# A change to a kernel

A Trainium2 kernel in Tile. Each change is traced through the code before it is run; then its result is given, and at the end why.

## The inputs

From the reference program:

~~~python
D_MODEL = 1024
BATCH = 1
SEQ = 512
DEPTH = 1
MIX_WIDTH = D_MODEL // 2
N_BRANCH = 4
EPS = 1e-6
RWKV_HEAD_DIM = 64
RWKV_HEADS = MIX_WIDTH // RWKV_HEAD_DIM
RWKV_DECAY_LORA = 64
RWKV_A_LORA = 64
RWKV_G_LORA = 128
RWKV_DECAY_SCALE = 0.6065306597
RWKV_GN_EPS = 64e-5
GLA_HEADS = 4
GLA_DK = MIX_WIDTH // 2
GLA_DV = MIX_WIDTH
GLA_GATE_LORA = 16
GLA_TAU = 16.0
GLA_CHUNK = 16
MLSTM_HEADS = 4
MLSTM_DQK = MIX_WIDTH // 2
MLSTM_DV = MIX_WIDTH
MLSTM_CONV = 4
MLSTM_CHUNK = 64
SSD_HEADS = 8
SSD_HEAD_DIM = MIX_WIDTH // SSD_HEADS
SSD_GROUPS = 2
SSD_HPG = SSD_HEADS // SSD_GROUPS
SSD_STATE = 128
SSD_CONV = 4
SSD_CHUNK = 128
SSD_CONV_DIM = MIX_WIDTH + 2 * SSD_GROUPS * SSD_STATE
D_FF = 2816
FFN_CONV = 3
RWKV_IN = 3 * MIX_WIDTH + RWKV_DECAY_LORA + RWKV_A_LORA + RWKV_G_LORA
GLA_IN = 2 * GLA_DK + 2 * GLA_DV + GLA_GATE_LORA
MLSTM_IN = 2 * MLSTM_DQK + 2 * MLSTM_DV + 2 * MLSTM_HEADS
SSD_IN = MIX_WIDTH + SSD_CONV_DIM + SSD_HEADS
GATE_IN = N_BRANCH * D_MODEL
~~~

The reference program's inputs, by name, type and shape:

~~~text
x: float32 [1, 512, 1024]
mix_norm_g: float32 [1, 1024]
w_in: float32 [1, 1024, 10528]
rwkv_mu: float32 [1, 1792]
rwkv_w0: float32 [1, 512]
rwkv_w_up: float32 [1, 64, 512]
rwkv_a0: float32 [1, 512]
rwkv_a_up: float32 [1, 64, 512]
rwkv_g_up: float32 [1, 128, 512]
rwkv_k_k: float32 [1, 512]
rwkv_k_a: float32 [1, 512]
rwkv_r_k: float32 [1, 8, 64]
rwkv_gn_g: float32 [1, 512]
rwkv_gn_b: float32 [1, 512]
gla_f_up: float32 [1, 16, 256]
gla_f_bias: float32 [1, 256]
gla_norm_g: float32 [1, 128]
mlstm_conv_w: float32 [1, 4, 512]
mlstm_conv_b: float32 [1, 512]
mlstm_i_bias: float32 [1, 4]
mlstm_f_bias: float32 [1, 4]
mlstm_norm_g: float32 [1, 512]
ssd_conv_w: float32 [1, 4, 1024]
ssd_conv_b: float32 [1, 1024]
ssd_dt_bias: float32 [1, 8]
ssd_a_log: float32 [1, 8]
ssd_d: float32 [1, 8]
ssd_norm_g: float32 [1, 512]
branch_proj: float32 [1, 4, 512, 1024]
w_out: float32 [1, 1024, 1024]
ffn_norm_g: float32 [1, 1024]
ffn_up: float32 [1, 1024, 5632]
ffn_conv_w: float32 [1, 3, 5632]
ffn_conv_b: float32 [1, 5632]
ffn_down: float32 [1, 2816, 1024]
final_norm_g: float32 [1024]
~~~

## The kernel

This version passes the check below. Parts that the changes do not touch are left out, as marked.

~~~python
from contextlib import ExitStack
import numpy as np
import concourse.bass as bass
import concourse.tile as tile
from concourse import mybir
from concourse._compat import with_exitstack
F32 = mybir.dt.float32
F32R = mybir.dt.float32r
AF = mybir.ActivationFunctionType
ALU = mybir.AluOpType
PSUM = bass.MemoryType.PSUM
DRAM = bass.MemoryType.DRAM
P = 128
T = 512
D = 1024
KD = D // P
MIX = 512
D_FF = 2816
NF = D_FF // P
EPS = 1e-6
GN_EPS = 64e-5
DECAY = 0.6065306597
FA, FB, FC, FD, FG = 0, 1792, 3344, 4888, 6432
HD = 64
C = 64
NCH = T // C
NB = T // P
TAPS = {}
PARTS = None
NW, NWG, NWR = 15, 24, 10
def _head_cols(base, hf, j):
    heads = (4 * hf + j, 4 * hf + 2 + j)
    return np.concatenate([base + h * HD + np.arange(HD) for h in heads])
def _perm():
    return np.concatenate([_head_cols(0, hf, j) for hf in range(2) for j in range(2)])
# ... lines 36 to 39 left out
    for hf in range(2):
# ... lines 41 to 60 left out
FM = _fm_order()
FM_NAMES = list(FM)
FM_AT = {n: i for i, n in enumerate(FM_NAMES)}
TM_COLS = {"gv": FB + 512, "sz": FD, "mv": FC + 512}
TM_AT = {n: 4 * i for i, n in enumerate(TM_COLS)}
_PF = [("mu", 14), ("w0", 4), ("a0", 4), ("kk", 4), ("ka", 4), ("rk", 4), ("gng", 4), ("gnb", 4),
       ("glb", 2), ("glg", 1), ("mcw", 16), ("mcb", 4), ("mng", 4), ("scw", 32), ("scb", 8), ("sng", 4),
       ("fcw", 132), ("fcb", 44), ("smb", 1), ("sma", 1)]
PF_AT, _n = {}, 0
for _name, _k in _PF:
    PF_AT[_name] = _n
    _n += _k
NPF = _n
def _consts():
    s = np.arange(P)[:, None]
    t = np.arange(P)[None, :]
    ident = (s == t).astype(np.float32)
    causal = (s <= t).astype(np.float32)
    bd32 = causal * (s // 32 == t // 32)
    s6, t6 = np.arange(P)[:, None] % 64, np.arange(64)[None, :]
    inc, st = (s6 <= t6).astype(np.float32), (s6 < t6).astype(np.float32)
    maskz = np.concatenate([inc, st, st, inc], axis=1)
    i2 = (s6 == t6).astype(np.float32)
    ob = np.stack([(np.arange(P) < 64), (np.arange(P) >= 64)], axis=1).astype(np.float32)
    return np.ascontiguousarray(np.concatenate([ident, causal, bd32, maskz, i2, ob], axis=1, dtype=np.float32))
_CW = [("ident", 128), ("causal", 128), ("bd32", 128), ("maskz", 256), ("i2", 64), ("ob", 2)]
# ... lines 87 to 90 left out
NC_ = _n
# ... lines 92 to 96 left out
    small = np.zeros((D, P), np.float32)
# ... lines 98 to 103 left out
    wo = f["w_out"][0].reshape(4, 2, P, 2, 512).transpose(3, 0, 2, 1, 4).reshape(8, P, D)
    up = f["ffn_up"][0].reshape(KD, P, 2, NF, P).transpose(3, 2, 1, 0, 4).reshape(2 * NF, P, D)
    dn = f["ffn_down"][0].reshape(NF // 2, 2, P, 2, 512).transpose(3, 0, 2, 1, 4).reshape(NF, P, D)
    pm = _perm()
# ... lines 108 to 116 left out
    rk = f["rwkv_r_k"][0].reshape(-1)
    pf = np.concatenate([
        np.stack(mus, 1), cols(f["rwkv_w0"][0][pm]), cols(f["rwkv_a0"][0][pm]), cols(f["rwkv_k_k"][0][pm]),
        cols(f["rwkv_k_a"][0][pm]), cols(rk[pm]), cols(f["rwkv_gn_g"][0]), cols(f["rwkv_gn_b"][0]),
        cols(f["gla_f_bias"][0]), cols(f["gla_norm_g"][0]),
        np.concatenate([cols(f["mlstm_conv_w"][0][k]) for k in range(4)], 1), cols(f["mlstm_conv_b"][0]), cols(f["mlstm_norm_g"][0]),
        np.concatenate([cols(f["ssd_conv_w"][0][k]) for k in range(4)], 1), cols(f["ssd_conv_b"][0]), cols(f["ssd_norm_g"][0]),
        np.concatenate([cols(f["ffn_conv_w"][0][k]) for k in range(3)], 1), cols(f["ffn_conv_b"][0]), smb, sma], axis=1)
    wau = np.concatenate([f["rwkv_w_up"][0][:, pm], f["rwkv_a_up"][0][:, pm]], axis=0)
    gup = f["rwkv_g_up"][0]
    fup = f["gla_f_up"][0]
# ... lines 128 to 132 left out
def kernel_body(ctx: ExitStack, tc: tile.TileContext, A, out):
    nc = tc.nc
    V, S, G, PE = nc.vector, nc.scalar, nc.gpsimd, nc.tensor
    def on(p):
        return PARTS is None or p in PARTS
    def tap(name, ap):
        if name in TAPS:
            nc.sync.dma_start(TAPS[name], ap)
    cp = ctx.enter_context(tc.tile_pool(name="cp", bufs=1))
    wp = ctx.enter_context(tc.tile_pool(name="wp", bufs=1))
    psd = ctx.enter_context(tc.tile_pool(name="psd", bufs=4, space=PSUM))
    psm = ctx.enter_context(tc.tile_pool(name="psm", bufs=4, space=PSUM))
    dr = ctx.enter_context(tc.tile_pool(name="dr", bufs=1, space=DRAM))
    def pd():
        return psd.tile([P, T], F32, tag="d", name="psd")
    def pm():
        return psm.tile([P, T], F32, tag="m", name="psm")
    cst = cp.tile([P, NC_], F32, name="cst")
    pf = cp.tile([P, NPF], F32, name="pf")
    K = {n: cst[:, a:b] for n, (a, b) in C_AT.items()}
    ident = K["ident"]
    def col(name, i=0, lo=0, hi=P):
        return pf[lo:hi, PF_AT[name] + i:PF_AT[name] + i + 1]
    def split_w(src):
        raw = wp.tile([P, D], F32, tag="raw", name="raw", bufs=2)
        nc.sync.dma_start(raw, src)
        parts = []
        for h in range(2):
            hi = wp.tile([P, 512], F32R, tag="hi", name="hi", bufs=3)
            lo = wp.tile([P, 512], F32R, tag="lo", name="lo", bufs=3)
            hs = slice(512 * h, 512 * h + 512)
            with tc.high_priority(400):
                S.copy(hi, raw[:, hs])
                V.tensor_tensor(lo, raw[:, hs], hi.bitcast(F32), op=ALU.subtract)
            parts.append((hi, lo))
        return parts
    def mm3(ps, lh, ll, rh, rl, first, last):
        PE.matmul(ps, lh, rh, start=first, stop=False)
        PE.matmul(ps, lh, rl, start=False, stop=False)
        PE.matmul(ps, ll, rh, start=False, stop=last)
    x_v = A["x"].rearrange("(b p) d -> p b d", p=P)
    mhalf = cp.tile([P, 32], F32, name="mhalf")
    V.memset(mhalf, -0.5)
    one = cp.tile([P, 1], F32, name="one")
    V.memset(one, 1.0)
    def rpow(dst, src, scale, eps):
        w = src.shape[-1]
        V.tensor_scalar(dst, src, scalar1=scale, scalar2=eps, op0=ALU.mult, op1=ALU.add)
        G.tensor_tensor(dst, dst, mhalf[0:dst.shape[0], 0:w], op=ALU.pow)
    def split_fm(hi, lo, ps):
        S.copy(hi, ps)
        V.tensor_tensor(lo, ps, hi.bitcast(F32), op=ALU.subtract)
    uh = cp.tile([P, KD, T], F32R, name="uh")
    ul = cp.tile([P, KD, T], F32R, name="ul")
    def norm_T(xt, gb, b, pool, dh, dl):
        sq = pool.tile([P, D], F32, tag="sq", name="sq", bufs=1)
        ss = pool.tile([P, 1], F32, tag="ss", name="ss", bufs=2)
        S.activation(sq, xt, AF.Square, accum_out=ss)
        rpow(ss, ss, 1.0 / D, EPS)
        un = pool.tile([P, D], F32, tag="un", name="un", bufs=2)
        V.scalar_tensor_tensor(un, xt, ss, gb, op0=ALU.mult, op1=ALU.mult)
        for q in range(2):
            ps = pm()
# ... lines 196 to 200 left out
    np_ = p0.enter_context(tc.tile_pool(name="np", bufs=1))
    xt = np_.tile([P, NB, D], F32, name="xt")
    nc.sync.dma_start(xt[:, 0], x_v[:, 0])
    g1 = np_.tile([P, D], F32, name="g1")
# ... lines 205 to 214 left out
    mx = ExitStack()
    mp = mx.enter_context(tc.tile_pool(name="mp", bufs=1))
    def fm(name):
        w = split_w(A["wfm"][FM_AT[name]])
        ps = pd()
        for k in range(KD):
            hi, lo = w[k // 4]
            ks = slice((k % 4) * P, (k % 4 + 1) * P)
            mm3(ps, hi[:, ks], lo[:, ks], uh[:, k], ul[:, k], k == 0, k == KD - 1)
        return ps
    def tm(name):
        pss = [pd() for _ in range(NB)]
        for q in range(4):
            w = split_w(A["wtm"][TM_AT[name] + q])
            for kk in range(2):
                hi, lo = w[kk]
                k = 2 * q + kk
                first, last = k == 0, k == KD - 1
                for b in range(NB):
                    bs = slice(b * P, (b + 1) * P)
                    PE.matmul(pss[b], uh[:, k, bs], hi, start=first, stop=False)
                    PE.matmul(pss[b], uh[:, k, bs], lo, start=False, stop=False)
                    PE.matmul(pss[b], ul[:, k, bs], hi, start=False, stop=last)
        return pss
    wpool = [mp, NW]
    def t2(pool=None):
        pl, n = pool or wpool
        return pl.tile([P, T], F32, tag="w", name="w", bufs=n)
    def resets(n):
        m = t2()
        G.memset(m, 1.0)
        G.memset(m[:, 0:T:n], 0.0)
        return m
    wau = mp.tile([P, 512], F32, name="wau")
    nc.scalar.dma_start(wau, A["wau"])
    gup = mp.tile([P, 512], F32, name="gup")
    nc.scalar.dma_start(gup, A["gup"])
    fup = mp.tile([16, 256], F32, name="fup")
    nc.scalar.dma_start(fup, A["fup"])
    dskip = mp.tile([P, 8], F32, name="dskip")
    nc.scalar.dma_start(dskip, A["gvec"][3 * D:3 * D + 8].partition_broadcast(P))
    V.tensor_scalar(dskip, dskip, scalar1=0.5, scalar2=None, op0=ALU.mult)
    omu = mp.tile([P, 14], F32, name="omu")
    V.tensor_scalar(omu, pf[:, PF_AT["mu"]:PF_AT["mu"] + 14], scalar1=-1.0, scalar2=1.0, op0=ALU.mult, op1=ALU.add)
    hwa = mp.tile([P, 8], F32, name="hwa")
    V.tensor_scalar(hwa, pf[:, PF_AT["w0"]:PF_AT["w0"] + 8], scalar1=0.5, scalar2=None, op0=ALU.mult)
    oka = mp.tile([P, 4], F32, name="oka")
    V.tensor_scalar(oka, pf[:, PF_AT["ka"]:PF_AT["ka"] + 4], scalar1=-1.0, scalar2=1.0, op0=ALU.mult, op1=ALU.add)
    hng = mp.tile([P, 5], F32, name="hng")
    V.tensor_scalar(hng[:, 0:1], col("glg"), scalar1=0.5, scalar2=None, op0=ALU.mult)
    V.tensor_scalar(hng[:, 1:5], pf[:, PF_AT["mng"]:PF_AT["mng"] + 4], scalar1=0.5, scalar2=None, op0=ALU.mult)
    rkb = mp.tile([P, 4, HD], F32, name="rkb")
    V.tensor_copy(rkb, pf[:, PF_AT["rk"]:PF_AT["rk"] + 4].unsqueeze(2).to_broadcast([P, 4, HD]))
    merged = [None] * KD
    def out_tiles(i):
        oh = mp.tile([P, 4, T], F32R, tag="oh", name=f"oh{i}", bufs=1)
        ol = mp.tile([P, 4, T], F32R, tag="ol", name=f"ol{i}", bufs=1)
        return oh, ol
    def emit_out(name, os_):
        oh, ol = out_tiles(name)
        for j in range(4):
            S.copy(oh[:, j], os_[j])
            G.tensor_tensor(ol[:, j], os_[j], oh[:, j].bitcast(F32), op=ALU.subtract)
        tap(name + "oh", oh.bitcast(F32))
        tap(name + "ol", ol.bitcast(F32))
        return oh, ol
    def branch(i, oh, ol, kind, mh=None, ml=None):
        w = None
        for j in range(KD):
            if j % 2 == 0:
                w = split_w(A["bp"][i * 4 + j // 2])
            pg = fm(f"gt{i * 8 + j}")
            th = t2()
            S.activation(th, pg, AF.Tanh, scale=0.5)
            ps = pd()
            bh, bl = w[j % 2]
            for k in range(4):
                cs = slice(k * P, (k + 1) * P)
                mm3(ps, bh[:, cs], bl[:, cs], oh[:, k], ol[:, k], k == 0, k == 3)
            if kind == "first":
                merged[j] = mp.tile([P, T], F32, tag="mg", name=f"mg{j}", bufs=KD)
                V.scalar_tensor_tensor(merged[j], th, 1.0, ps, op0=ALU.add, op1=ALU.mult)
            else:
                V.scalar_tensor_tensor(th, th, 1.0, ps, op0=ALU.add, op1=ALU.mult)
                if kind == "mid":
                    G.tensor_tensor(merged[j], merged[j], th, op=ALU.add)
                else:
                    G.tensor_tensor(th, merged[j], th, op=ALU.add)
                    S.copy(mh[:, j], th)
                    G.tensor_tensor(ml[:, j], th, mh[:, j].bitcast(F32), op=ALU.subtract)
    def shift(ps, mi):
        y = t2()
        S.activation(y, ps, AF.Identity, scale=omu[:, mi:mi + 1])
        V.scalar_tensor_tensor(y[:, 1:T], ps[:, 0:T - 1], col("mu", mi), y[:, 1:T], op0=ALU.mult, op1=ALU.add)
        return y
    def rwkv_lo():
        wa = mp.tile([P, T], F32, name="wa")
        ps = fm("wa")
        S.activation(wa, ps, AF.Identity, scale=omu[:, 0:1])
        V.scalar_tensor_tensor(wa[:, 1:T], ps[:, 0:T - 1], col("mu", 0), wa[:, 1:T], op0=ALU.mult, op1=ALU.add)
        S.activation(wa[0:64], wa[0:64], AF.Tanh)
        sg = mp.tile([P, T], F32, name="sg")
        ps = fm("gl")
        S.activation(sg, ps, AF.Identity, scale=omu[:, 1:2])
        V.scalar_tensor_tensor(sg[:, 1:T], ps[:, 0:T - 1], col("mu", 1), sg[:, 1:T], op0=ALU.mult, op1=ALU.add)
        S.activation(sg, sg, AF.Tanh, scale=0.5)
        V.tensor_scalar(sg, sg, scalar1=0.5, scalar2=0.5, op0=ALU.mult, op1=ALU.add)
        return wa, sg
    def rwkv_proj(hf):
        m0 = 2 + 6 * hf
        jt = lambda j: 2 * hf + j
        ks = [shift(fm(f"k{hf}{j}"), m0 + j) for j in range(2)]
        psn = pm()
        for j in range(2):
            sq = t2()
            S.activation(sq, ks[j], AF.Square, scale=col("kk", jt(j)))
            for b in range(NB):
                PE.matmul(psn[:, j * 8 + b:j * 8 + b + 5:4], sq[:, b * P:(b + 1) * P], K["ob"], start=True, stop=True)
        nn = mp.tile([P, 16], F32, tag="nn", name="nn", bufs=1)
        V.tensor_scalar(nn, psn[:, 0:16], scalar1=1e-24, scalar2=None, op0=ALU.max)
        G.tensor_tensor(nn, nn, mhalf[:, 0:16], op=ALU.pow)
        pst = pm()
        PE.transpose(pst[0:16, 0:P], nn, ident)
        nt = mp.tile([16, P], F32, tag="nt", name="nt", bufs=2)
        V.tensor_copy(nt, pst[0:16, 0:P])
        nd = dr.tile([2, 2, T], F32, name=f"nd{hf}")
        nc.sync.dma_start(nd.rearrange("j h (b t) -> (j h b) t", b=NB), nt)
        nb = [t2(), t2()]
        for j in range(2):
            for h2 in range(2):
                nc.sync.dma_start(nb[j][64 * h2:64 * h2 + 64], nd[j, h2, :].partition_broadcast(64))
        rs = [shift(fm(f"r{hf}{j}"), m0 + 2 + j) for j in range(2)]
        vs = []
        for j in range(2):
            ps = fm(f"v{hf}{j}")
            y = t2()
            S.activation(y, ps, AF.Identity, scale=omu[:, m0 + 4 + j:m0 + 5 + j])
            V.scalar_tensor_tensor(y[:, 1:T], ps[:, 0:T - 1], col("mu", m0 + 4 + j), y[:, 1:T], op0=ALU.mult, op1=ALU.add)
            vs.append(y)
        return ks, rs, vs, nb
    def rwkv_half(hf, wa, sg, os_, ks, rs, vs, nb):
        m0 = 2 + 6 * hf
        jt = lambda j: 2 * hf + j
        UV = [None] * NCH
        for pr in range(NCH // 2):
# ... lines 360 to 362 left out
            for par in range(2):
                c = 2 * pr + par
                UV[c] = rp.tile([P, 4, HD], F32, tag="uv", name=f"uv{hf}{c}", bufs=8)
                rr = slice(64 * par, 64 * par + 64)
                S.copy(UV[c][rr].rearrange("p a b -> p (a b)"), psv[rr, 0:256])
        bks, krs, rks = [], [], []
        Dk = rp.tile([P, 2, NCH], F32, tag="Dk", name="Dk", bufs=2)
        rs64 = resets(C)
        for j in range(2):
            jj = jt(j)
            js = slice(jj * P, (jj + 1) * P)
            psw = pm()
            PE.matmul(psw, wau[0:64, js], wa[0:64, :], start=True, stop=True)
            lw = t2()
            S.activation(lw, psw, AF.Tanh, scale=0.5, bias=hwa[:, jj:jj + 1])
            V.tensor_scalar(lw, lw, scalar1=-0.5 * DECAY, scalar2=-0.5 * DECAY, op0=ALU.mult, op1=ALU.add)
            cc = lw
            V.tensor_tensor_scan(cc, data0=rs64, data1=lw, initial=0.0, op0=ALU.mult, op1=ALU.add)
            E3 = t2()
# ... lines 382 to 384 left out
            S.activation(E2, cc, AF.Exp, scale=-1.0)
            psa = pm()
            PE.matmul(psa, wau[64:128, js], wa[64:128, :], start=True, stop=True)
            at = t2()
# ... lines 389 to 396 left out
            bk = rp.tile([P, NCH, P], F32, tag="b4", name="bk", bufs=3)
# ... lines 398 to 401 left out
            kr = rp.tile([P, NCH, 3, C], F32, tag="kr", name="kr", bufs=2)
# ... lines 403 to 415 left out
        for h2 in range(2):
            psb = pm()
            for j in range(2):
                PE.matmul(psb[64 * j:64 * j + 64, :], rkb[64 * h2:64 * h2 + 64, jt(j), :], rks[j][64 * h2:64 * h2 + 64, :], start=True, stop=True)
# ... lines 420 to 422 left out
        lr = dr.tile([64, 32, 64], F32, name=f"lr{hf}")
        zms, GA = [], [None] * NCH
        for pr in range(NCH // 2):
            zm = rp.tile([P, 2, 2, 384], F32, tag="zm", name=f"zm{hf}{pr}", bufs=4)
# ... lines 427 to 444 left out
            for par in range(2):
                c = 2 * pr + par
                a = 64 if par == 0 else 0
                cs = 4 * (par * 4 + pr)
                nc.sync.dma_start(lr[:, cs:cs + 4, :].rearrange("s (j x) t -> s j (x t)", j=2), zm[a:a + 64, par, :, 128:256])
                vr = slice(64 - a, 128 - a)
                psa = pm()
                GA[c] = rp.tile([P, 2, 2, HD], F32, tag="ga", name=f"ga{hf}{c}", bufs=8)
                for h2 in range(2):
                    orow = slice(64 - 64 * h2, 128 - 64 * h2)
                    for j in range(2):
                        o = 128 + 64 * h2
                        PE.matmul(psa[orow, j * HD:(j + 1) * HD], zm[vr, par, j, o:o + 64], UV[c][vr, 2 * h2 + j], start=True, stop=True)
                    S.copy(GA[c][orow, h2].rearrange("p a b -> p (a b)"), psa[orow, 0:128])
                    if c == 0:
                        G.memset(GA[c][64 * h2:64 * h2 + 64, h2], 0.0)
            zms.append(zm)
        Ls = rp.tile([P, 32, 32], F32, tag="b4", name="Ls", bufs=3)
        for i in range(2):
            nc.sync.dma_start(Ls[32 * i:32 * i + 32], lr[32 * i:32 * i + 32, :, 32 * i:32 * i + 32].rearrange("s u t -> u s t"))
        M = rp.tile([P, 32, 32], F32, tag="b4", name="Mi", bufs=3)
        Ls, M = Ls[0:64], M[0:64]
        Mf = M.rearrange("p a b -> p (a b)")
        tmpf = rp.tile([64, 256], F32, tag="Mt", name="Mt", bufs=1)
# ... lines 469 to 477 left out
        mnd = dr.tile([64, 32, 32], F32, name=f"mnd{hf}")
        mtd = dr.tile([64, 32, 32], F32, name=f"mtd{hf}")
        nc.sync.dma_start(mnd, M)
        nc.sync.dma_start(mtd, Ls)
        MT = rp.tile([P, 16, 64], F32, tag="MT", name="MT", bufs=1)
        MN = t2().rearrange("p (u t) -> p u t", u=16)
        G.memset(MT, 0.0)
        for par in range(2):
# ... lines 486 to 495 left out
        for par in range(2):
# ... lines 497 to 507 left out
        Yt = rp.tile([P, NCH, 2, HD], F32, tag="b4", name="Yt", bufs=3)
        for c in range(NCH):
            pr, par = c // 2, c % 2
            a = 64 if par == 0 else 0
            ur = slice(a, a + 64)
            zm, uv, ga = zms[pr], UV[c], GA[c]
            psx = pm()
            x4 = psx.rearrange("p (u t) -> p u t", t=HD)
            for h2 in range(2):
                for j in range(2):
                    PE.matmul(x4[ur, 2 * h2 + j], krs[j][:, c, 2 - 2 * h2], ga[:, h2, j], start=True, stop=True)
            xs = rp.tile([P, 256], F32, tag="xs", name="xs", bufs=2)
            V.tensor_scalar(xs[ur], psx[ur, 0:256], scalar1=-1.0, scalar2=None, op0=ALU.mult)
            for h2 in range(2):
                for j in range(2):
                    PE.matmul(x4[ur, 4 + 2 * h2 + j], MT[ur, pr * 4 + j * 2 + h2, :], xs[ur, (2 * h2 + j) * HD:(2 * h2 + j + 1) * HD], start=True, stop=True)
            V.tensor_copy(uv[ur].rearrange("p a b -> p (a b)"), psx[ur, 256:512])
            for h2 in range(2):
# ... lines 526 to 528 left out
                for j in range(2):
                    js = slice(j * HD, (j + 1) * HD)
                    lz = zm[:, par, j, 0:128] if h2 == 0 else zm[:, par, j, 256:384]
                    if c:
                        ri = krs[j][rr, c, 0:2] if h2 == 0 else krs[j][rr, c, 1:3]
                        PE.matmul(psy[:, js], ri.rearrange("p a b -> p (a b)"), ga[rr, h2, j], start=True, stop=False)
                    PE.matmul(psy[:, js], lz, uv[:, 2 * h2 + j], start=(c == 0), stop=True)
                if c < NCH - 1:
                    V.tensor_tensor(GA[c + 1][rr, h2], psy[rr, 0:128].rearrange("p (j v) -> p j v", j=2),
                                    Dk[rr, :, c:c + 1].to_broadcast([64, 2, HD]), op=ALU.mult)
                S.copy(Yt[yr, c].rearrange("p a b -> p (a b)"), psy[yr, 0:128])
        tap(f"Yt{hf}", Yt)
        m1 = rp.tile([P, 16], F32, tag="gm", name="gm", bufs=1)
        Yv = Yt.rearrange("p c j v -> p (c j) v")
        V.tensor_reduce(m1, Yv, axis=mybir.AxisListType.X, op=ALU.add)
        V.tensor_scalar(m1, m1, scalar1=1.0 / HD, scalar2=None, op0=ALU.mult)
        V.tensor_tensor(Yv, Yv, m1.unsqueeze(2).to_broadcast([P, 16, HD]), op=ALU.subtract)
        sq = rp.tile([P, 16, HD], F32, tag="b4", name="gsq", bufs=3)
        S.activation(sq, Yv, AF.Square)
        v1 = rp.tile([P, 16], F32, tag="gv", name="gv", bufs=1)
        V.tensor_reduce(v1, sq, axis=mybir.AxisListType.X, op=ALU.add)
        rpow(v1, v1, 1.0 / HD, GN_EPS)
        V.tensor_tensor(Yv, Yv, v1.unsqueeze(2).to_broadcast([P, 16, HD]), op=ALU.mult)
        o2 = [t2(), t2()]
        for q in range(2):
# ... lines 554 to 560 left out
        for h2 in range(2):
            jn = 2 * hf + h2
            psg = pm()
            PE.matmul(psg, gup[:, jn * P:(jn + 1) * P], sg, start=True, stop=True)
            G.tensor_tensor(o2[h2], o2[h2], bvs[h2], op=ALU.add)
            V.tensor_tensor(o2[h2], o2[h2], psg, op=ALU.mult)
            os_[jn] = o2[h2]
    smt = mp.tile([P, T], F32, name="smt")
    lsg = mp.tile([P, T], F32, name="lsg")
    def small():
        w = split_w(A["wsm"][0])
        ps = pd()
        for k in range(KD):
            hi, lo = w[k // 4]
            ks = slice((k % 4) * P, (k % 4 + 1) * P)
            mm3(ps, hi[:, ks], lo[:, ks], uh[:, k], ul[:, k], k == 0, k == KD - 1)
        S.activation(smt, ps, AF.Identity, bias=col("smb"))
        ab = t2()
        S.activation(ab, ps, AF.Abs, bias=col("smb"))
        S.activation(ab, ab, AF.Exp, scale=-1.0)
        S.activation(lsg, ab, AF.Ln, bias=one)
    def gla():
        qs, ks, E = [], [], []
        for p in range(2):
            ps = pm()
            PE.matmul(ps, fup[:, p * P:(p + 1) * P], smt[0:16, :], start=True, stop=True)
# ... lines 587 to 600 left out
        for p in range(2):
# ... lines 602 to 614 left out
            dk = mp.tile([P, 16], F32, tag="gdk", name="gdk", bufs=2)
# ... lines 616 to 628 left out
            U = [t2() for _ in range(4)]
# ... lines 630 to 642 left out
            for h2 in range(2):
# ... lines 644 to 662 left out
                o = t2()
# ... lines 664 to 671 left out
        rn = mp.tile([P, 16], F32, tag="grn", name="grn", bufs=1)
# ... lines 673 to 682 left out
    def row_bcast(rn, n, name):
        pst = pm()
        PE.transpose(pst[0:4 * n, 0:P], rn, ident)
        nt = mp.tile([4 * n, P], F32, tag="nt", name="nt", bufs=2)
        V.tensor_copy(nt, pst[0:4 * n, 0:P])
        nd = dr.tile([n, T], F32, name=name)
# ... lines 689 to 695 left out
    def conv4(ps, w, b, n, i):
        y = t2()
        S.activation(y, ps, AF.Identity, scale=col(w, 3 * n + i), bias=col(b, i))
        for k in range(3):
            d = 3 - k
            V.scalar_tensor_tensor(y[:, d:T], ps[:, 0:T - d], col(w, k * n + i), y[:, d:T], op0=ALU.mult, op1=ALU.add)
        th = t2()
        S.activation(th, y, AF.Tanh, scale=0.5)
        V.scalar_tensor_tensor(y, th, 1.0, y, op0=ALU.add, op1=ALU.mult)
        return y
    def mlstm():
        q = [conv4(fm(f"mq{i}"), "mcw", "mcb", 4, i) for i in range(4)]
        fr = slice(64, 68)
        lf, B, g, M = t2(), t2(), t2(), t2()
        V.scalar_tensor_tensor(lf[fr], smt[fr], 0.0, lsg[fr], op0=ALU.min, op1=ALU.subtract)
        ones = t2()
        G.memset(ones, 1.0)
        V.tensor_tensor_scan(B[fr], data0=ones[fr], data1=lf[fr], initial=0.0, op0=ALU.mult, op1=ALU.add)
        S.copy(g[fr], smt[32:36])
        V.tensor_tensor(g[fr], g[fr], B[fr], op=ALU.subtract)
        V.tensor_tensor_scan(M[fr], data0=g[fr], data1=g[fr], initial=0.0, op0=ALU.max, op1=ALU.max)
        V.tensor_tensor(lf[fr], B[fr], M[fr], op=ALU.add)
        V.tensor_scalar(lf[fr], lf[fr], scalar1=-80.0, scalar2=None, op0=ALU.max)
        S.activation(lf[fr], lf[fr], AF.Exp, scale=-1.0)
        md = dr.tile([4, T], F32, name="md")
        nc.sync.dma_start(md, M[fr])
        Mb = []
        for h in range(4):
            mb = t2((ro, NWR))
# ... lines 725 to 730 left out
        gt = mp.tile([P, NB, 8], F32, tag="mgt", name="mgt", bufs=1)
# ... lines 732 to 734 left out
        for b in range(NB):
            v = mp.tile([P, 4, P + 1], F32, tag="w", name="mv", bufs=NW)
# ... lines 737 to 740 left out
        for h in range(4):
# ... lines 742 to 754 left out
            st = mp.tile([P, NB, 2], F32, tag="mst", name="mst", bufs=2)
# ... lines 756 to 778 left out
    def ssd(sp):
        sr = slice(96, 104)
        X = [conv4(fm(f"sx{i}"), "scw", "scb", 8, i) for i in range(8)]
        Bs, Cs = X[4:6], X[6:8]
        dt, ah = t2(), t2()
        V.scalar_tensor_tensor(dt[sr], smt[sr], 0.0, lsg[sr], op0=ALU.max, op1=ALU.add)
        ea = mp.tile([P, 1], F32, name="ea")
        S.activation(ea, col("sma"), AF.Exp)
        V.tensor_scalar(ah[sr], dt[sr], scalar1=ea[sr], scalar2=-1.0, op0=ALU.mult, op1=ALU.mult)
        rs = resets(P)
        V.tensor_tensor_scan(rs[sr], data0=rs[sr], data1=ah[sr], initial=0.0, op0=ALU.mult, op1=ALU.add)
        ah = rs
        ad = dr.tile([8, T], F32, name="ad")
# ... lines 792 to 797 left out
        tk = mp.tile([P, NB, 2, 8], F32, tag="stk", name="stk", bufs=1)
# ... lines 799 to 808 left out
        for b in range(NB):
            bs = slice(b * P, (b + 1) * P)
            ahb = sp.tile([P, 8, P], F32, tag="sab", name="sab", bufs=2)
            nc.sync.dma_start(ahb, ad[:, bs].partition_broadcast(P))
            dtk, atk = tk[:, b, 0], tk[:, b, 1]
            f = mp.tile([P, 5, 8], F32, tag="sf", name="sf", bufs=2)
# ... lines 815 to 838 left out
            Bt = sp.tile([P, 2, P], F32, tag="sbt", name="sbt", bufs=2)
# ... lines 840 to 882 left out
    small()
    outs = {}
    gp_ctx = ExitStack()
    gp = gp_ctx.enter_context(tc.tile_pool(name="gp", bufs=1))
    wpool[:] = [gp, NWG]
    if on("g"):
        outs["g"] = emit_out("g", gla())
    if on("s"):
        o_s = ssd(gp)
    if on("out"):
        branch(1, *outs["g"], "first")
    if on("s"):
        outs["s"] = emit_out("s", o_s)
    wpool[:] = [mp, NW]
    gp_ctx.close()
    rp_ctx = ExitStack()
    rp = rp_ctx.enter_context(tc.tile_pool(name="rp", bufs=1, reuse_waits="tile"))
    if on("r"):
        o_r = [None] * 4
        wa, sg = rwkv_lo()
        pj = rwkv_proj(0)
        rwkv_half(0, wa, sg, o_r, *pj)
        pj = rwkv_proj(1)
    if on("out"):
        branch(3, *outs["s"], "mid")
    if on("r"):
        rwkv_half(1, wa, sg, o_r, *pj)
        outs["r"] = emit_out("r", o_r)
    rp_ctx.close()
    mo_ctx = ExitStack()
    mo = mo_ctx.enter_context(tc.tile_pool(name="mo", bufs=1, side="right", reuse_waits="tile"))
    mh = mo.tile([P, KD, T], F32R, name="mh")
    ml = mo.tile([P, KD, T], F32R, name="ml")
    ro_ctx = ExitStack()
    ro = ro_ctx.enter_context(tc.tile_pool(name="ro", bufs=1, side="right", reuse_waits="tile"))
    if on("m"):
        o_m = mlstm()
    if on("out"):
        branch(0, *outs["r"], "mid")
    if on("m"):
        outs["m"] = emit_out("m", o_m)
    if not on("out"):
        return
    branch(2, *outs["m"], "last", mh, ml)
    ro_ctx.close()
    mx.close()
    hx = ExitStack()
    hp = ctx.enter_context(tc.tile_pool(name="hp", bufs=1, reuse_waits="tile"))
    h2 = hp.tile([P, NB, D], F32, name="h2")
    gb2 = hp.tile([P, D], F32, name="gb2")
    nc.sync.dma_start(gb2, A["gvec"][D:2 * D].partition_broadcast(P))
    gb3 = hp.tile([P, D], F32, name="gb3")
    nc.sync.dma_start(gb3, A["gvec"][2 * D:3 * D].partition_broadcast(P))
    op = hx.enter_context(tc.tile_pool(name="op", bufs=1, reuse_waits="tile"))
    woh = op.tile([P, 16, 512], F32R, name="woh")
    wol = op.tile([P, 16, 512], F32R, name="wol")
    for i in range(8):
        raw = wp.tile([P, D], F32, tag="raw", name="raw", bufs=2)
        nc.sync.dma_start(raw, A["wo"][i])
        r2 = raw.rearrange("p (k c) -> p k c", c=512)
        S.copy(woh[:, 2 * i:2 * i + 2], r2)
        V.tensor_tensor(wol[:, 2 * i:2 * i + 2], r2, woh[:, 2 * i:2 * i + 2].bitcast(F32), op=ALU.subtract)
    for b in range(NB):
        bs = slice(b * P, (b + 1) * P)
        xr = op.tile([P, D], F32, tag="xr", name="xr", bufs=2)
# ... lines 948 to 961 left out
    fp = ctx.enter_context(tc.tile_pool(name="fp", bufs=1, reuse_waits="tile"))
    ah = fp.tile([P, NF, T], F32R, name="ah")
    al = fp.tile([P, NF, T], F32R, name="al")
    def conv3(i, j):
        w = split_w(A["up"][2 * i + j])
        ps = pd()
# ... lines 968 to 972 left out
        y = fp.tile([P, T], F32, tag="y", name="y", bufs=6)
        S.activation(y, ps, AF.Identity, scale=col("fcw", 2 * 44 + n), bias=col("fcb", n))
# ... lines 975 to 982 left out
        G.tensor_tensor(yv, yg, yv, op=ALU.mult)
# ... lines 984 to 1000 left out
    for b in range(NB):
        sq = fp.tile([P, D], F32, tag="sq", name="sq", bufs=2)
        ss = fp.tile([P, 1], F32, tag="ss", name="ss", bufs=4)
# ... lines 1004 to 1007 left out
def kernel(**inputs):
# ... lines 1009 to 1013 left out
    for name, a in packed.items():
        arrays[f"in_{name}_dram"] = a
        aps[name] = nc.dram_tensor(f"in_{name}_dram", a.shape, mybir.dt.from_np(a.dtype), kind="ExternalInput").ap()
    out = nc.dram_tensor("out_0_dram", (1, T, D), F32, kind="ExternalOutput").ap()
# ... lines 1018 to 1022 left out
~~~

## The check

Each version is built for the chip and then run in the instruction-level simulator with its race detector on. The run must end, and the outputs must be finite and agree with the reference within bounds. A version can fail by a data race, a semaphore race, a deadlock, NaN or inf, wrong values, a read of memory that it has not written, or a refusal by the build. The simulator fills memory that was never written with NaN and refuses most reads of bytes that still belong to an earlier tile. Tile gives a tile its slot at its first write; tiles of one tag take their slots in the order in which the code first writes them, while other ready work may be reordered; a deadlock over slots is found when the kernel is built.

## Change 1, to the kernel above

~~~diff
--- before.py
+++ after.py
@@ -26,8 +26,9 @@
 NCH = T // C
 NB = T // P
 TAPS = {}
+NRAW = 3
 PARTS = None
-NW, NWG, NWR = 15, 24, 10
+NW, NWG, NWS, NWM, NTH = 13, 15, 22, 21, 2
 def _head_cols(base, hf, j):
     heads = (4 * hf + j, 4 * hf + 2 + j)
     return np.concatenate([base + h * HD + np.arange(HD) for h in heads])
@@ -154,16 +155,16 @@
     def col(name, i=0, lo=0, hi=P):
         return pf[lo:hi, PF_AT[name] + i:PF_AT[name] + i + 1]
     def split_w(src):
-        raw = wp.tile([P, D], F32, tag="raw", name="raw", bufs=2)
-        nc.sync.dma_start(raw, src)
         parts = []
         for h in range(2):
+            hs = slice(512 * h, 512 * h + 512)
+            raw = wp.tile([P, 512], F32, tag="raw", name="raw", bufs=NRAW)
+            nc.sync.dma_start(raw, src[:, hs])
             hi = wp.tile([P, 512], F32R, tag="hi", name="hi", bufs=3)
             lo = wp.tile([P, 512], F32R, tag="lo", name="lo", bufs=3)
-            hs = slice(512 * h, 512 * h + 512)
             with tc.high_priority(400):
-                S.copy(hi, raw[:, hs])
-                V.tensor_tensor(lo, raw[:, hs], hi.bitcast(F32), op=ALU.subtract)
+                S.copy(hi, raw)
+                V.tensor_tensor(lo, raw, hi.bitcast(F32), op=ALU.subtract)
             parts.append((hi, lo))
         return parts
     def mm3(ps, lh, ll, rh, rl, first, last):
@@ -189,7 +190,7 @@
         ss = pool.tile([P, 1], F32, tag="ss", name="ss", bufs=2)
         S.activation(sq, xt, AF.Square, accum_out=ss)
         rpow(ss, ss, 1.0 / D, EPS)
-        un = pool.tile([P, D], F32, tag="un", name="un", bufs=2)
+        un = pool.tile([P, D], F32, tag="un", name="un", bufs=1)
         V.scalar_tensor_tensor(un, xt, ss, gb, op0=ALU.mult, op1=ALU.mult)
         for q in range(2):
             ps = pm()
@@ -212,8 +213,7 @@
     p0.close()
     tap("uh", uh.bitcast(F32))
     tap("ul", ul.bitcast(F32))
-    mx = ExitStack()
-    mp = mx.enter_context(tc.tile_pool(name="mp", bufs=1))
+    mp = ctx.enter_context(tc.tile_pool(name="mp", bufs=1))
     def fm(name):
         w = split_w(A["wfm"][FM_AT[name]])
         ps = pd()
@@ -245,12 +245,6 @@
         G.memset(m, 1.0)
         G.memset(m[:, 0:T:n], 0.0)
         return m
-    wau = mp.tile([P, 512], F32, name="wau")
-    nc.scalar.dma_start(wau, A["wau"])
-    gup = mp.tile([P, 512], F32, name="gup")
-    nc.scalar.dma_start(gup, A["gup"])
-    fup = mp.tile([16, 256], F32, name="fup")
-    nc.scalar.dma_start(fup, A["fup"])
     dskip = mp.tile([P, 8], F32, name="dskip")
     nc.scalar.dma_start(dskip, A["gvec"][3 * D:3 * D + 8].partition_broadcast(P))
     V.tensor_scalar(dskip, dskip, scalar1=0.5, scalar2=None, op0=ALU.mult)
@@ -263,12 +257,12 @@
     hng = mp.tile([P, 5], F32, name="hng")
     V.tensor_scalar(hng[:, 0:1], col("glg"), scalar1=0.5, scalar2=None, op0=ALU.mult)
     V.tensor_scalar(hng[:, 1:5], pf[:, PF_AT["mng"]:PF_AT["mng"] + 4], scalar1=0.5, scalar2=None, op0=ALU.mult)
-    rkb = mp.tile([P, 4, HD], F32, name="rkb")
-    V.tensor_copy(rkb, pf[:, PF_AT["rk"]:PF_AT["rk"] + 4].unsqueeze(2).to_broadcast([P, 4, HD]))
     merged = [None] * KD
+    def ob():
+        return mp.tile([P, T], F32, tag="ob", name="ob", bufs=4)
     def out_tiles(i):
-        oh = mp.tile([P, 4, T], F32R, tag="oh", name=f"oh{i}", bufs=1)
-        ol = mp.tile([P, 4, T], F32R, tag="ol", name=f"ol{i}", bufs=1)
+        oh = br.tile([P, 4, T], F32R, tag="oh", name=f"oh{i}", bufs=1)
+        ol = br.tile([P, 4, T], F32R, tag="ol", name=f"ol{i}", bufs=1)
         return oh, ol
     def emit_out(name, os_):
         oh, ol = out_tiles(name)
@@ -284,7 +278,7 @@
             if j % 2 == 0:
                 w = split_w(A["bp"][i * 4 + j // 2])
             pg = fm(f"gt{i * 8 + j}")
-            th = t2()
+            th = br.tile([P, T], F32, tag="th", name="th", bufs=NTH)
             S.activation(th, pg, AF.Tanh, scale=0.5)
             ps = pd()
             bh, bl = w[j % 2]
@@ -292,7 +286,7 @@
                 cs = slice(k * P, (k + 1) * P)
                 mm3(ps, bh[:, cs], bl[:, cs], oh[:, k], ol[:, k], k == 0, k == 3)
             if kind == "first":
-                merged[j] = mp.tile([P, T], F32, tag="mg", name=f"mg{j}", bufs=KD)
+                merged[j] = br.tile([P, T], F32, tag="mg", name=f"mg{j}", bufs=KD)
                 V.scalar_tensor_tensor(merged[j], th, 1.0, ps, op0=ALU.add, op1=ALU.mult)
             else:
                 V.scalar_tensor_tensor(th, th, 1.0, ps, op0=ALU.add, op1=ALU.mult)
@@ -307,13 +301,23 @@
         S.activation(y, ps, AF.Identity, scale=omu[:, mi:mi + 1])
         V.scalar_tensor_tensor(y[:, 1:T], ps[:, 0:T - 1], col("mu", mi), y[:, 1:T], op0=ALU.mult, op1=ALU.add)
         return y
+    rs64, W = [None], {}
     def rwkv_lo():
-        wa = mp.tile([P, T], F32, name="wa")
+        rs64[0] = rp.tile([P, T], F32, name="rs64")
+        G.memset(rs64[0], 1.0)
+        G.memset(rs64[0][:, 0:T:C], 0.0)
+        W["wau"] = rp.tile([P, 512], F32, name="wau")
+        nc.scalar.dma_start(W["wau"], A["wau"])
+        W["gup"] = rp.tile([P, 512], F32, name="gup")
+        nc.scalar.dma_start(W["gup"], A["gup"])
+        W["rkb"] = rp.tile([P, 4, HD], F32, name="rkb")
+        V.tensor_copy(W["rkb"], pf[:, PF_AT["rk"]:PF_AT["rk"] + 4].unsqueeze(2).to_broadcast([P, 4, HD]))
+        wa = rp.tile([P, T], F32, name="wa")
         ps = fm("wa")
         S.activation(wa, ps, AF.Identity, scale=omu[:, 0:1])
         V.scalar_tensor_tensor(wa[:, 1:T], ps[:, 0:T - 1], col("mu", 0), wa[:, 1:T], op0=ALU.mult, op1=ALU.add)
         S.activation(wa[0:64], wa[0:64], AF.Tanh)
-        sg = mp.tile([P, T], F32, name="sg")
+        sg = rp.tile([P, T], F32, name="sg")
         ps = fm("gl")
         S.activation(sg, ps, AF.Identity, scale=omu[:, 1:2])
         V.scalar_tensor_tensor(sg[:, 1:T], ps[:, 0:T - 1], col("mu", 1), sg[:, 1:T], op0=ALU.mult, op1=ALU.add)
@@ -352,6 +356,7 @@
             V.scalar_tensor_tensor(y[:, 1:T], ps[:, 0:T - 1], col("mu", m0 + 4 + j), y[:, 1:T], op0=ALU.mult, op1=ALU.add)
             vs.append(y)
         return ks, rs, vs, nb
+    last_pe = [None]
     def rwkv_half(hf, wa, sg, os_, ks, rs, vs, nb):
         m0 = 2 + 6 * hf
         jt = lambda j: 2 * hf + j
@@ -367,24 +372,25 @@
                 S.copy(UV[c][rr].rearrange("p a b -> p (a b)"), psv[rr, 0:256])
         bks, krs, rks = [], [], []
         Dk = rp.tile([P, 2, NCH], F32, tag="Dk", name="Dk", bufs=2)
-        rs64 = resets(C)
         for j in range(2):
             jj = jt(j)
             js = slice(jj * P, (jj + 1) * P)
             psw = pm()
-            PE.matmul(psw, wau[0:64, js], wa[0:64, :], start=True, stop=True)
+            with tc.issue_after(last_pe[0]) if last_pe[0] is not None else ExitStack():
+                PE.matmul(psw, W["wau"][0:64, js], wa[0:64, :], start=True, stop=True)
             lw = t2()
             S.activation(lw, psw, AF.Tanh, scale=0.5, bias=hwa[:, jj:jj + 1])
             V.tensor_scalar(lw, lw, scalar1=-0.5 * DECAY, scalar2=-0.5 * DECAY, op0=ALU.mult, op1=ALU.add)
             cc = lw
-            V.tensor_tensor_scan(cc, data0=rs64, data1=lw, initial=0.0, op0=ALU.mult, op1=ALU.add)
+            V.tensor_tensor_scan(cc, data0=rs64[0], data1=lw, initial=0.0, op0=ALU.mult, op1=ALU.add)
             E3 = t2()
             S.activation(E3, cc, AF.Exp)
             V.tensor_copy(Dk[:, j], E3[:, C - 1:T:C])
             E2 = cc
             S.activation(E2, cc, AF.Exp, scale=-1.0)
             psa = pm()
-            PE.matmul(psa, wau[64:128, js], wa[64:128, :], start=True, stop=True)
+            with tc.issue_after(last_pe[0]) if last_pe[0] is not None else ExitStack():
+                PE.matmul(psa, W["wau"][64:128, js], wa[64:128, :], start=True, stop=True)
             at = t2()
             S.activation(at, psa, AF.Tanh, scale=0.5, bias=hwa[:, 4 + jj:5 + jj])
             V.tensor_scalar(at, at, scalar1=0.5, scalar2=0.5, op0=ALU.mult, op1=ALU.add)
@@ -416,7 +422,7 @@
         for h2 in range(2):
             psb = pm()
             for j in range(2):
-                PE.matmul(psb[64 * j:64 * j + 64, :], rkb[64 * h2:64 * h2 + 64, jt(j), :], rks[j][64 * h2:64 * h2 + 64, :], start=True, stop=True)
+                PE.matmul(psb[64 * j:64 * j + 64, :], W["rkb"][64 * h2:64 * h2 + 64, jt(j), :], rks[j][64 * h2:64 * h2 + 64, :], start=True, stop=True)
             bv = t2()
             V.tensor_tensor(bv, psb, vs[h2], op=ALU.mult)
             bvs.append(bv)
@@ -447,17 +453,6 @@
                 a = 64 if par == 0 else 0
                 cs = 4 * (par * 4 + pr)
                 nc.sync.dma_start(lr[:, cs:cs + 4, :].rearrange("s (j x) t -> s j (x t)", j=2), zm[a:a + 64, par, :, 128:256])
-                vr = slice(64 - a, 128 - a)
-                psa = pm()
-                GA[c] = rp.tile([P, 2, 2, HD], F32, tag="ga", name=f"ga{hf}{c}", bufs=8)
-                for h2 in range(2):
-                    orow = slice(64 - 64 * h2, 128 - 64 * h2)
-                    for j in range(2):
-                        o = 128 + 64 * h2
-                        PE.matmul(psa[orow, j * HD:(j + 1) * HD], zm[vr, par, j, o:o + 64], UV[c][vr, 2 * h2 + j], start=True, stop=True)
-                    S.copy(GA[c][orow, h2].rearrange("p a b -> p (a b)"), psa[orow, 0:128])
-                    if c == 0:
-                        G.memset(GA[c][64 * h2:64 * h2 + 64, h2], 0.0)
             zms.append(zm)
         Ls = rp.tile([P, 32, 32], F32, tag="b4", name="Ls", bufs=3)
         for i in range(2):
@@ -506,17 +501,34 @@
                 PE.matmul(p2[a:a + 32, u], Y2[a + 32:a + 64, u], MT[a + 32:a + 64, u, 32:64], start=True, stop=True)
             S.activation(MT[a:a + 32, :, 32:64], p2[a:a + 32], AF.Copy, scale=-1.0)
         Yt = rp.tile([P, NCH, 2, HD], F32, tag="b4", name="Yt", bufs=3)
+        def make_ga(c):
+            pr, par = c // 2, c % 2
+            a = 64 if par == 0 else 0
+            vr = slice(64 - a, 128 - a)
+            psa = pm()
+            GA[c] = rp.tile([P, 2, 2, HD], F32, tag="ga", name=f"ga{hf}{c}", bufs=2)
+            for h2 in range(2):
+                orow = slice(64 - 64 * h2, 128 - 64 * h2)
+                for j in range(2):
+                    o = 128 + 64 * h2
+                    PE.matmul(psa[orow, j * HD:(j + 1) * HD], zms[pr][vr, par, j, o:o + 64], UV[c][vr, 2 * h2 + j], start=True, stop=True)
+                S.copy(GA[c][orow, h2].rearrange("p a b -> p (a b)"), psa[orow, 0:128])
+                if c == 0:
+                    G.memset(GA[c][64 * h2:64 * h2 + 64, h2], 0.0)
+        make_ga(0)
         for c in range(NCH):
             pr, par = c // 2, c % 2
             a = 64 if par == 0 else 0
             ur = slice(a, a + 64)
+            if c < NCH - 1:
+                make_ga(c + 1)
             zm, uv, ga = zms[pr], UV[c], GA[c]
             psx = pm()
             x4 = psx.rearrange("p (u t) -> p u t", t=HD)
             for h2 in range(2):
                 for j in range(2):
                     PE.matmul(x4[ur, 2 * h2 + j], krs[j][:, c, 2 - 2 * h2], ga[:, h2, j], start=True, stop=True)
-            xs = rp.tile([P, 256], F32, tag="xs", name="xs", bufs=2)
+            xs = rp.tile([P, 256], F32, tag="xs", name="xs", bufs=1)
             V.tensor_scalar(xs[ur], psx[ur, 0:256], scalar1=-1.0, scalar2=None, op0=ALU.mult)
             for h2 in range(2):
                 for j in range(2):
@@ -532,7 +544,7 @@
                     if c:
                         ri = krs[j][rr, c, 0:2] if h2 == 0 else krs[j][rr, c, 1:3]
                         PE.matmul(psy[:, js], ri.rearrange("p a b -> p (a b)"), ga[rr, h2, j], start=True, stop=False)
-                    PE.matmul(psy[:, js], lz, uv[:, 2 * h2 + j], start=(c == 0), stop=True)
+                    last_pe[0] = PE.matmul(psy[:, js], lz, uv[:, 2 * h2 + j], start=(c == 0), stop=True).ins
                 if c < NCH - 1:
                     V.tensor_tensor(GA[c + 1][rr, h2], psy[rr, 0:128].rearrange("p (j v) -> p j v", j=2),
                                     Dk[rr, :, c:c + 1].to_broadcast([64, 2, HD]), op=ALU.mult)
@@ -549,7 +561,7 @@
         V.tensor_reduce(v1, sq, axis=mybir.AxisListType.X, op=ALU.add)
         rpow(v1, v1, 1.0 / HD, GN_EPS)
         V.tensor_tensor(Yv, Yv, v1.unsqueeze(2).to_broadcast([P, 16, HD]), op=ALU.mult)
-        o2 = [t2(), t2()]
+        o2 = [mp.tile([P, T], F32, tag="oa", name="oa", bufs=2) for _ in range(2)] if hf == 0 else [ob(), ob()]
         for q in range(2):
             ps = pm()
             for c in range(4):
@@ -561,13 +573,16 @@
         for h2 in range(2):
             jn = 2 * hf + h2
             psg = pm()
-            PE.matmul(psg, gup[:, jn * P:(jn + 1) * P], sg, start=True, stop=True)
+            PE.matmul(psg, W["gup"][:, jn * P:(jn + 1) * P], sg, start=True, stop=True)
             G.tensor_tensor(o2[h2], o2[h2], bvs[h2], op=ALU.add)
             V.tensor_tensor(o2[h2], o2[h2], psg, op=ALU.mult)
             os_[jn] = o2[h2]
-    smt = mp.tile([P, T], F32, name="smt")
     lsg = mp.tile([P, T], F32, name="lsg")
+    Z = {}
     def small():
+        Z["fup"] = fup = gA.tile([16, 256], F32, name="fup")
+        nc.scalar.dma_start(fup, A["fup"])
+        Z["smt"] = smt = gA.tile([P, T], F32, name="smt")
         w = split_w(A["wsm"][0])
         ps = pd()
         for k in range(KD):
@@ -579,11 +594,14 @@
         S.activation(ab, ps, AF.Abs, bias=col("smb"))
         S.activation(ab, ab, AF.Exp, scale=-1.0)
         S.activation(lsg, ab, AF.Ln, bias=one)
+        V.scalar_tensor_tensor(lsg[64:68], smt[64:68], 0.0, lsg[64:68], op0=ALU.min, op1=ALU.subtract)
+        V.scalar_tensor_tensor(lsg[96:104], smt[96:104], 0.0, lsg[96:104], op0=ALU.max, op1=ALU.add)
+        S.copy(lsg[32:36], smt[32:36])
     def gla():
         qs, ks, E = [], [], []
         for p in range(2):
             ps = pm()
-            PE.matmul(ps, fup[:, p * P:(p + 1) * P], smt[0:16, :], start=True, stop=True)
+            PE.matmul(ps, Z["fup"][:, p * P:(p + 1) * P], Z["smt"][0:16, :], start=True, stop=True)
             x = t2()
             S.activation(x, ps, AF.Identity, bias=col("glb", p))
             la = t2()
@@ -660,7 +678,7 @@
                         b0, c0 = (n - 1) // 4, (n - 1) % 4
                         cs = slice(32 * n, 32 * n + 32)
                         PE.matmul(pso[:, cs], U[c0][rr, b0 * P:(b0 + 1) * P], qb[rr, cs], start=False, stop=(ci == 3))
-                o = t2()
+                o = ob()
                 S.copy(o, pso)
                 os_.append(o)
         psq = pm()
@@ -693,8 +711,8 @@
             nc.sync.dma_start(r, nd[h].partition_broadcast(P))
             res.append(r)
         return res
-    def conv4(ps, w, b, n, i):
-        y = t2()
+    def conv4(ps, w, b, n, i, pool=None):
+        y = t2(pool)
         S.activation(y, ps, AF.Identity, scale=col(w, 3 * n + i), bias=col(b, i))
         for k in range(3):
             d = 3 - k
@@ -707,11 +725,10 @@
         q = [conv4(fm(f"mq{i}"), "mcw", "mcb", 4, i) for i in range(4)]
         fr = slice(64, 68)
         lf, B, g, M = t2(), t2(), t2(), t2()
-        V.scalar_tensor_tensor(lf[fr], smt[fr], 0.0, lsg[fr], op0=ALU.min, op1=ALU.subtract)
         ones = t2()
         G.memset(ones, 1.0)
-        V.tensor_tensor_scan(B[fr], data0=ones[fr], data1=lf[fr], initial=0.0, op0=ALU.mult, op1=ALU.add)
-        S.copy(g[fr], smt[32:36])
+        V.tensor_tensor_scan(B[fr], data0=ones[fr], data1=lsg[fr], initial=0.0, op0=ALU.mult, op1=ALU.add)
+        S.copy(g[fr], lsg[32:36])
         V.tensor_tensor(g[fr], g[fr], B[fr], op=ALU.subtract)
         V.tensor_tensor_scan(M[fr], data0=g[fr], data1=g[fr], initial=0.0, op0=ALU.max, op1=ALU.max)
         V.tensor_tensor(lf[fr], B[fr], M[fr], op=ALU.add)
@@ -721,7 +738,7 @@
         nc.sync.dma_start(md, M[fr])
         Mb = []
         for h in range(4):
-            mb = t2((ro, NWR))
+            mb = t2()
             nc.sync.dma_start(mb, md[h].partition_broadcast(P))
             Mb.append(mb)
         pst = pm()
@@ -733,7 +750,7 @@
         pv = tm("mv")
         vt = []
         for b in range(NB):
-            v = mp.tile([P, 4, P + 1], F32, tag="w", name="mv", bufs=NW)
+            v = pM.tile([P, 4, P + 1], F32, tag="w", name="mv", bufs=NWM)
             S.copy(v[:, :, 0:P], pv[b].rearrange("p (h v) -> p h v", h=4))
             G.memset(v[:, :, P:P + 1], 1.0)
             vt.append(v)
@@ -780,8 +797,7 @@
         sr = slice(96, 104)
         X = [conv4(fm(f"sx{i}"), "scw", "scb", 8, i) for i in range(8)]
         Bs, Cs = X[4:6], X[6:8]
-        dt, ah = t2(), t2()
-        V.scalar_tensor_tensor(dt[sr], smt[sr], 0.0, lsg[sr], op0=ALU.max, op1=ALU.add)
+        dt, ah = lsg, t2()
         ea = mp.tile([P, 1], F32, name="ea")
         S.activation(ea, col("sma"), AF.Exp)
         V.tensor_scalar(ah[sr], dt[sr], scalar1=ea[sr], scalar2=-1.0, op0=ALU.mult, op1=ALU.mult)
@@ -880,68 +896,79 @@
             S.activation(o, ps, AF.Copy, scale=col("sng", i))
             os_.append(o)
         return os_
-    small()
     outs = {}
-    gp_ctx = ExitStack()
-    gp = gp_ctx.enter_context(tc.tile_pool(name="gp", bufs=1))
-    wpool[:] = [gp, NWG]
-    if on("g"):
-        outs["g"] = emit_out("g", gla())
-    if on("s"):
-        o_s = ssd(gp)
-    if on("out"):
-        branch(1, *outs["g"], "first")
-    if on("s"):
-        outs["s"] = emit_out("s", o_s)
-    wpool[:] = [mp, NW]
-    gp_ctx.close()
-    rp_ctx = ExitStack()
-    rp = rp_ctx.enter_context(tc.tile_pool(name="rp", bufs=1, reuse_waits="tile"))
+    def region(name, n, **kw):
+        c = ExitStack()
+        p = c.enter_context(tc.tile_pool(name=name, bufs=1, reuse_waits="tile", **kw))
+        wpool[:] = [p, n]
+        return c
+    rp_ctx = region("rp", NW)
+    rp = wpool[0]
+    o_r = [None] * 4
     if on("r"):
-        o_r = [None] * 4
         wa, sg = rwkv_lo()
         pj = rwkv_proj(0)
         rwkv_half(0, wa, sg, o_r, *pj)
+    cA = region("gA", NWG, side="right")
+    gA = wpool[0]
+    small()
+    if on("g"):
+        o_g = gla()
+    cA.close()
+    br_ctx = region("br", 0, side="right")
+    br = wpool[0]
+    if on("g"):
+        outs["g"] = emit_out("g", o_g)
+    wpool[:] = [rp, NW]
+    if on("r"):
         pj = rwkv_proj(1)
+        rwkv_half(1, wa, sg, o_r, *pj)
     if on("out"):
-        branch(3, *outs["s"], "mid")
+        branch(1, *outs["g"], "first")
     if on("r"):
-        rwkv_half(1, wa, sg, o_r, *pj)
         outs["r"] = emit_out("r", o_r)
     rp_ctx.close()
-    mo_ctx = ExitStack()
-    mo = mo_ctx.enter_context(tc.tile_pool(name="mo", bufs=1, side="right", reuse_waits="tile"))
-    mh = mo.tile([P, KD, T], F32R, name="mh")
-    ml = mo.tile([P, KD, T], F32R, name="ml")
-    ro_ctx = ExitStack()
-    ro = ro_ctx.enter_context(tc.tile_pool(name="ro", bufs=1, side="right", reuse_waits="tile"))
+    cS = region("pS", NWS)
+    pS = wpool[0]
+    if on("s"):
+        o_s = ssd(pS)
+    if on("out"):
+        branch(0, *outs["r"], "mid")
+    if on("s"):
+        outs["s"] = emit_out("s", o_s)
+    cS.close()
+    cM = region("pM", NWM, side="right")
+    pM = wpool[0]
     if on("m"):
         o_m = mlstm()
     if on("out"):
-        branch(0, *outs["r"], "mid")
+        branch(3, *outs["s"], "mid")
     if on("m"):
         outs["m"] = emit_out("m", o_m)
+    cM.close()
     if not on("out"):
         return
+    mo_ctx = ExitStack()
+    mo = mo_ctx.enter_context(tc.tile_pool(name="mo", bufs=1, reuse_waits="tile"))
+    mh = mo.tile([P, KD, T], F32R, name="mh")
+    ml = mo.tile([P, KD, T], F32R, name="ml")
     branch(2, *outs["m"], "last", mh, ml)
-    ro_ctx.close()
-    mx.close()
+    br_ctx.close()
     hx = ExitStack()
-    hp = ctx.enter_context(tc.tile_pool(name="hp", bufs=1, reuse_waits="tile"))
+    hp = ctx.enter_context(tc.tile_pool(name="hp", bufs=1, side="right", reuse_waits="tile"))
     h2 = hp.tile([P, NB, D], F32, name="h2")
     gb2 = hp.tile([P, D], F32, name="gb2")
     nc.sync.dma_start(gb2, A["gvec"][D:2 * D].partition_broadcast(P))
     gb3 = hp.tile([P, D], F32, name="gb3")
     nc.sync.dma_start(gb3, A["gvec"][2 * D:3 * D].partition_broadcast(P))
-    op = hx.enter_context(tc.tile_pool(name="op", bufs=1, reuse_waits="tile"))
+    op = hx.enter_context(tc.tile_pool(name="op", bufs=1, side="right", reuse_waits="tile"))
     woh = op.tile([P, 16, 512], F32R, name="woh")
     wol = op.tile([P, 16, 512], F32R, name="wol")
-    for i in range(8):
-        raw = wp.tile([P, D], F32, tag="raw", name="raw", bufs=2)
-        nc.sync.dma_start(raw, A["wo"][i])
-        r2 = raw.rearrange("p (k c) -> p k c", c=512)
-        S.copy(woh[:, 2 * i:2 * i + 2], r2)
-        V.tensor_tensor(wol[:, 2 * i:2 * i + 2], r2, woh[:, 2 * i:2 * i + 2].bitcast(F32), op=ALU.subtract)
+    for i in range(16):
+        raw = wp.tile([P, 512], F32, tag="raw", name="raw", bufs=NRAW)
+        nc.sync.dma_start(raw, A["wo"][i // 2][:, (i % 2) * 512:(i % 2 + 1) * 512])
+        S.copy(woh[:, i], raw)
+        V.tensor_tensor(wol[:, i], raw, woh[:, i].bitcast(F32), op=ALU.subtract)
     for b in range(NB):
         bs = slice(b * P, (b + 1) * P)
         xr = op.tile([P, D], F32, tag="xr", name="xr", bufs=2)
~~~

### Trace

1. The hunks, in order.
 - Constants: `NRAW` 3; `NW` 15→13; `NWG` 24→15; new `NWS` 22, `NWM` 21, `NTH` 2; `NWR` gone.
 - `split_w` and the `wo` loop: "raw" becomes [P, 512] with 3 buffers.
 - `norm_T`: `un` takes one buffer.
 - `mp` lives on `ctx`. `wau`, `gup`, `rkb`, `wa`, `sg`, `rs64` move to `rp`; `fup`, `smt` to `gA`; `oh`, `ol`, `th`, `mg` to `br`.
 - New tags "ob" (4) and "oa" (2) in `mp` for branch outputs.
 - `issue_after(last_pe[0])` wraps the two `wau` matmuls.
 - `make_ga` moves into the recurrence; "ga" 8→2, "xs" 2→1.
 - `small` folds the gate formulas into `lsg`; `mlstm` and `ssd` read `lsg`.
 - Regions are reordered: rp, gA, br, pS, pM, mo, hp, op.

2. `split_w`: first half has `raw` = columns 0..511, second half 512..1023, each copied by `S.copy(hi, raw)` and subtracted. `hi` and `lo` keep order and count, so `w[k // 4]` still finds k 0..3 and 4..7. The `wo` loop: i=0 loads `A["wo"][0]` columns 0..511 into `woh[:, 0]`; i=1 columns 512..1023 into `woh[:, 1]`; i=15 reads row 7, second half. This equals the former `(k c)` split.

3. Can `make_ga` read overwritten data? For c=0, a=64, so `vr` is 0..63 and `ur` is 64..127. The recurrence writes only `uv[ur]`; `make_ga` reads `UV[c][vr...]`, the rows filled by `S.copy(UV[c][rr]...)`, par 0 giving 0..63. No printed line changes `zm` columns 128:256 after they are built, and the `lr` DMA only reads them. The values match the early version.

4. Do two GA slots suffice? Before the loop GA[0] takes one. Trip 0 makes GA[1], reads GA[0], then V writes `GA[c + 1][rr, h2]`. Trip 1 makes GA[2], whose first write `S.copy(GA[c][orow, h2]...)` waits for GA[0]'s readers, all in trip 0 and earlier in code. Trip 6 makes GA[7] after GA[5]'s last use in trip 5; trip 7 makes none. Each wait points backwards. For c=0 the `G.memset` covers the halves the copies leave, rows 0..63 for h2=0 and 64..127 for h2=1. The definition of `rr` in the recurrence is left out, but its code is unchanged.

5. PSUM in a trip: `psa` for c+1, then `psx`, then `psy`, from four "m" slots. `psa` is drained by two S copies that need only the GA slot, released by earlier matmuls. No consumer waits on a later tile. In `psa`, the two j matmuls use disjoint columns with `start=True` and nothing accumulates; clearing bits over the bank loses no data, as the Trainium skill's PSUM page states. One `xs` slot merely delays the V write until the previous trip's four matmuls end.

6. `issue_after`: in half 0 `last_pe[0]` is None while the `wau` matmuls are traced, so `ExitStack()` stands in. In half 1 it is half 0's c=7 matmul, earlier in code on the same engine. Half 0's recurrence needs nothing from half 1, so the edge closes no cycle.

7. `rp` slots, 13 for "w". The old 15 served half 1 with two of half 0's `o2` tiles and `rs64` also in the pool. Those three left, and this half's `o2` moved too. The old need, at most 15, becomes at most 12. `rs64`, `wau`, `gup` and `rkb` are each written in `rwkv_lo` before any half reads them.

8. "ob": `gla` writes four, read by `emit_out("g", o_g)`. Half 1's two `ob()` come after that in code, so slots return. Half 0 uses "oa", held until `emit_out("r", o_r)`. The outputs outlive `cA.close()` because `o = ob()` is in `mp`; the closing lines of `gla` are left out.

9. `br`: one `oh`/`ol` slot. Emissions g, r, s, m are separated by branch(1), branch(0), branch(3), each earlier in code than the next emission. `merged` starts with "first" in branch(1), then two "mid", then "last". None of these calls `t2`, so `region("br", 0)` leaving n=0 is harmless before `wpool[:] = [rp, NW]`.

10. `lsg`: Ln writes all rows; then rows 64:68 get min(x,0)−lsg, rows 96:104 max(x,0)+lsg, and rows 32:36 take `smt`. Rows are disjoint, partition starts 32, 64, 96 agree between operands. `mlstm` scans `lsg[fr]` and copies `lsg[32:36]`; `ssd` uses `dt = lsg` at `sr`. These are the old formulas. `lf` is now first written by B+M before it is read. `smt` can go with `gA`.

11. mlstm slots: formerly 15 "w" plus the `Mb` four in `ro` (a second user would have lost its name), at most 19 live; now 21. `ssd` had 24 and loses `dt`; 22 is enough if the old peak was at most 22. `gla` had 24 and has 15 plus four "ob". Both bodies are partly left out, so these two peaks cannot be counted.

12. Space, bytes per partition. cp: 2848+1184+128+32+32768 = 36960. wp: 18432. mp, printed tiles: 192 of small constants, 8192+4096+2048 for ob, oa, lsg, 64+1024 for nn, nt, and 992 for the rest = 16608. Sum 72000.
 br: 16384+4096+16384 = 36864.
 rp: w 26624, uv 8192, Dk 128, b4 12288, kr 12288, zm 24576, ga 2048, Mt 1024, MT 4096, xs 1024, gm and gv 128, and 11264 for the moved tiles = 103680.
 Total 212544 against about 208 KiB, so the printed tiles fit by about 300. gA needs 30720+1024+2048 = 33792, less than br. The Trainium skill gives that limit as approximate.

13. Late regions: mo 32768, hp 24576, op 65536+8192 (xr) on 72000 give 203072; a `norm_T` there would add about 8.2 KB, still below 212992, which is where one `un` buffer helps. Then fp's printed tiles 90112+12288+8192+128 with hp and 72000 give 207296, provided `mo_ctx` closes in the left-out lines; it already existed there.

14. Stack order: right side gA opens and closes, then br, pM; pM closes, then br; then hp and op. Left side: rp closes, pS opens and closes, then mo. Each close takes the top of its side. The new regions use `reuse_waits="tile"`.

15. Weighing: no printed line gives a wrong value, a race or an unwritten read. The riskiest new access is the late GA computation on two slots, closed by the backward waits of step 4 and the separate rows of step 3. The remaining doubts are the margin of about 300 bytes and the uncounted slot peaks of `gla` (15) and `ssd` (22), where a shortage would be a deadlock at build time. A pass is forecast.

Verdict before the run: it passes the check (chance of passing: 71 in 100).

### Result

The version passed the check.

## Why change 1 passed

A near version deadlocked:

~~~text
DeadlockException: Deadlock detected!
Tile ob_1821 (needed by I-1822, InstTensorCopy from kernel.py::678) is waiting for a slot of tag 'ob' (without tag= or offset=, a tile's tag is its name) of pool 'mp' (bufs=4); all of that tag's slots are held by ob_1180, ob_1181, ob_1608, ob_1637.
Tile psd_2088 (needed by I-2089, InstMatmult from kernel.py::171) is waiting for a slot of tag 'd' of pool 'psd' (bufs=4); all of that tag's slots are held by psd_1906, psd_1948, psd_1990, psd_2032.
[cut]
~~~

From that version to this one (the hunks that bear on the fault; 5 others are left out):

~~~diff
--- before.py
+++ after.py
@@ -562,5 +562,5 @@
         rpow(v1, v1, 1.0 / HD, GN_EPS)
         V.tensor_tensor(Yv, Yv, v1.unsqueeze(2).to_broadcast([P, 16, HD]), op=ALU.mult)
-        o2 = [ob(), ob()]
+        o2 = [mp.tile([P, T], F32, tag="oa", name="oa", bufs=2) for _ in range(2)] if hf == 0 else [ob(), ob()]
         for q in range(2):
             ps = pm()
~~~

The easiest place to break was the four-slot tag "ob" in `mp`. Half 0's two outputs stay live across `gla()` until `emit_out("r", o_r)`, which comes after `rwkv_half(1, ...)` and `branch(1, ...)`. `gla` then takes four `ob()` tiles of its own, all still to be read by `emit_out("g", o_g)`. That is six live tiles.

The line that keeps it right is `o2 = [mp.tile([P, T], F32, tag="oa", name="oa", bufs=2) for _ in range(2)] if hf == 0 else [ob(), ob()]`. Half 0 gets its own two slots, `gla` has all four of "ob", and half 1's two come after `emit_out("g", o_g)`.

The near version had `o2 = [ob(), ob()]` for both halves. Its message shows the four slots held by ob_1180, ob_1181 (half 0, likely) and ob_1608, ob_1637 (`gla`'s first two, likely). `gla`'s third, ob_1821, waits at I-1822, likely `S.copy(o, pso)`. The stalled psd_2088 is likely a consequence; the message is cut. The rule comes from the message and the code: tiles of one tag that must be live together cannot exceed `bufs`. That deadlock is found while building, so nothing reaches a chip.

The trace in hindsight. The forecast was right. Step 8 decided it: "Half 0 uses "oa", held until `emit_out("r", o_r)`" separates half 0 from `gla`'s four. Step 15 ranked the GA slots as riskiest instead.

Step 7's "becomes at most 12" does not follow: `rs64` was made inside each half, after `rwkv_proj`, so it was not live throughout. That 13, which equals `NW`, is enough is shown by the pass.

Step 12's sums recount: 72000, 36864 and 103680 give 212544, about 300 bytes under the limit. Step 13's 203072 and 207296 recount too.

The pass settles the slot peaks of `gla` and `ssd` and the space margin. Steps 8, 11 and 13 leaned on left-out lines.

To carry over. When a change reorders branches and moves their outputs to a small shared tag, count every output of that tag still unread at each point of the new order, and give one held across another branch its own slots.
